# A change to a kernel

A Trainium2 kernel in raw Bass. Each change is traced through the code before it is run; then its result is given, and at the end why.

## The inputs

From the reference program:

~~~python
D_MODEL = 1024
BATCH = 1
SEQ = 512
DEPTH = 2
GRID_W = 64
CTX_LEN = 256
N_MIXERS = 2
N_CONV_LAYERS = (DEPTH + 1) // 2
N_ATTN_LAYERS = DEPTH // 2
CONV_WIDTH = 31
HEAD_DIM = 64
N_HEADS = D_MODEL // HEAD_DIM
N_KV_HEADS = N_HEADS // 4
GQA_GROUP = N_HEADS // N_KV_HEADS
QKV_DIM = (N_HEADS + 2 * N_KV_HEADS) * HEAD_DIM
WINDOW = 128
BLOCK = 128
ROPE_BASE = 10000.0
D_FF = 2816
FFN_CONV_WIDTH = 3
EPS = 1e-6
NEG = -1e30
DEPTH_2 = 1
MIX_WIDTH = D_MODEL
ATTN_HEADS = 6
ATTN_KV_HEADS = 2
ATTN_GROUP = ATTN_HEADS // ATTN_KV_HEADS
ATTN_WIDTH = ATTN_HEADS * HEAD_DIM
ATTN_KV_WIDTH = ATTN_KV_HEADS * HEAD_DIM
BLOCK_Q = 128
N_BUCKETS = 32
MAX_EXACT = N_BUCKETS // 2
MAX_DISTANCE = WINDOW
RWKV_HEADS = 6
RWKV_HEAD_DIM = 64
RWKV_WIDTH = RWKV_HEADS * RWKV_HEAD_DIM
D_DECAY_LORA = 32
D_AAA_LORA = 32
D_MV_LORA = 16
D_GATE_LORA = 64
RWKV_SHIFT_COLS = 3 * RWKV_WIDTH + D_DECAY_LORA + D_AAA_LORA + D_GATE_LORA
MEM_TOKENS = 256
MEM_HEADS = 4
CONV_WIDTH_2 = 3
def setup_inputs(seed=0):
    out = dict(first_inputs(seed))
    for name, value in second_inputs(seed + 1).items():
        if name != "x":
            out[name + "_2"] = value
    return out
def setup_inputs(seed=0):
    import zlib
    import numpy as np
    out = dict(_drawn_inputs(seed))
    spreads = {}
    factors = {'norm1_g': 3.09,
     'conv_b_pw1': 8.0,
     'conv_b_dw': 4.605,
     'conv_ln_g': 2.749,
     'conv_ln_b': 7.936,
     'conv_b_pw2': 4.519,
     'attn_sink': 64.0,
     'ffn_b_dw': 4.151,
     'attn_q_norm_2': 5.678,
     'attn_k_norm_2': 5.225,
     'attn_sinks_2': 41.488,
     'rwkv_w2_2': 8.394,
     'rwkv_k_k_2': 26.946,
     'rwkv_ln_b_2': 33.91,
     'mem_norm_g_2': 6.989,
     'mem_q_norm_2': 8.0,
     'mem_k_norm_2': 8.0,
     'conv_b_2': 11.91,
     'rel_bias_2': 4.381,
     'rwkv_a2_2': 3.026,
     'rwkv_k_a_2': 4.545,
     'rwkv_ln_w_2': 6.387,
     'ffn_norm_g_2': 2.743}
    for name, (base, spread) in spreads.items():
        noise = np.random.default_rng([zlib.crc32(name.encode()), seed]).standard_normal(out[name].shape)
        drawn = base * np.exp(spread * noise) if base else spread * noise
        out[name] = jnp.asarray(drawn.astype(out[name].dtype))
    for name, factor in factors.items():
        out[name] = (out[name] * factor).astype(out[name].dtype)
    return out
~~~

## The kernel

This version passes the check below. Parts that the changes do not touch are left out, as marked.

~~~python
from contextlib import ExitStack
import concourse.bass as bass
from concourse import mybir
import numpy as np
P = 128
D = 1024
KD = D // P
SEQ = 512
CTX = 256
TOK = SEQ + CTX
DFF = 2816
FT = DFF // P
HALF = FT // 2
# ... lines 14 to 19 stand in the diff
KAPPA = float(np.exp(-0.5))
NEG = -1e30
F32 = mybir.dt.float32
# ... lines 23 to 28 left out
def done(n):
    return n + LEAD
# ... lines 31 to 39 left out
COL, _n = {}, 0
for _name, _rows in PARAM_ROWS:
    COL[_name] = _n
    _n += _rows
N_ROWS = _n
PT = -(-N_ROWS // P)
# ... lines 46 to 54 left out
Q0, ROWS_OF, _q = {}, {}, 0
ROWS_AT = []
for _name, _chunks, _rows in STREAMS:
    Q0[_name], ROWS_OF[_name] = _q, _rows
    ROWS_AT += [_rows] * _chunks
    _q += _chunks
N_CHUNKS = dict((s[0], s[1]) for s in STREAMS)
Q_ALL = _q
ADA_FIRST = 2 * D // 256
NORMS = ["n10", "ln", "n20", "n11", "n21"]
NN = {s: i for i, s in enumerate(NORMS)}
def constants():
    eye = np.eye(P, dtype=np.float32)
    ones = np.ones((P, P), np.float32)
# ... lines 69 to 76 left out
    high = np.zeros((P, P), np.float32)
# ... lines 78 to 83 left out
    row, col = (pos // 64).astype(np.float32), (pos % 64).astype(np.float32)
# ... lines 85 to 87 left out
    before = np.where(k >= q, 0.0, NEG).astype(np.float32)
    after = np.where(k <= q, 0.0, NEG).astype(np.float32)
# ... lines 90 to 99 left out
    second = np.concatenate([low, high, anti, tri, mask] + levels, 1)
# ... lines 101 to 112 left out
class Program:
    def __init__(self, nc, ctx, A):
        self.nc, self.A, self.ctx = nc, A, ctx
        base = -(-nc.sbuf_base // 64) * 64
        self.top = base
        def region(nbytes):
            at = self.top
            self.top += -(-nbytes // 64) * 64
            return at
        def at(name, offset, shape, dt=F32):
            return nc.alloc_sbuf_tensor_at(name, [P] + shape, dt, offset=offset)
        self.h = at("h", region(KD * TOK * 4), [KD, TOK])
        r_x = region(2 * KD * TOK * 4)
        self.x_hi = at("x_hi", r_x, [KD, TOK], F32R)
        self.x_lo = at("x_lo", r_x + KD * TOK * 4, [KD, TOK], F32R)
        r_g = region(2 * HALF * TOK * 4)
        self.r_x, self.r_g = r_x, r_g
# ... lines 130 to 144 stand in the diff
        self.sm_neg = at("sm_neg", region(64), [4])
        self.sm_sum = at("sm_sum", region(64), [4])
        self.sm_sink = at("sm_sink", region(64), [4])
        self.sm_den = at("sm_den", region(64), [4])
        self.sm_rd = at("sm_rd", region(64), [4])
        self.nsinks = at("nsinks", region(24 * 4), [24])
        self.cend = at("cend", region(48 * 4), [4, 3, 4])
        self.gn = at("gn", region(6 * 6 * 4), [6, 6])
        self.fmg = at("fmg", region(32), [KD])
        self.mod_rows_at = region(4 * 256 * 4)
        self.mod_rows = at("mod_rows", self.mod_rows_at, [4 * 256])
        r_s = region(8 * TOK * 4)
        self.r_s = r_s
        assert self.top <= nc.sbuf_usable_end, (self.top, nc.sbuf_usable_end)
        ln = TOK * 4
# ... lines 160 to 165 stand in the diff
        self.mod_t = at("mod_t", r_s + 6 * ln, [2, P])
        self.x_rows = at("x_rows", r_g, [6, D])
        self.p_rows = at("p_rows", r_g + 6 * D * 4, [PT, P])
        self.m_rows = at("m_rows", r_s + 12288, [2, D])
        self.rt = at("rt", r_s + 20480, [SEQ])
        self.r1 = at("r1", r_s + 22528, [SEQ])
# ... lines 172 to 182 left out
        self.ada_first = [ada_x[:, i, :, :] for i in range(6)] + [ada_tail[:, i, :, :] for i in range(2)]
        self.ada_ring = [ada_tail[:, i, :, :] for i in range(2)] + [ada_s[:, i, :, :] for i in range(2)]
        self.vp = at("vp", r_g, [KD, self.vw])
        self.cv = at("cv", r_g + KD * self.vw * 4, [KD, TOK])
# ... lines 187 to 221 left out
        self.bias = nxt("bias", [6, 2 * P])
# ... lines 223 to 254 left out
        self.at = at
        self.ps = ctx.enter_context(nc.psum_tensor("ps", [P, 4096], F32))
    def sem(self, name, counting=True):
        return self.ctx.enter_context(self.nc.semaphore(name))
    def pair(self, n, lo=0, hi=TOK):
        return self.ps[:, n * 1024 + lo:n * 1024 + hi]
    def col(self, name, r=0):
        c = COL[name] + r
        return self.prm[:, c:c + 1]
# ... lines 264 to 275 left out
def build(nc, A, out, stop=None):
    with ExitStack() as ctx:
        build_in(nc, ctx, A, out, stop)
def build_in(nc, ctx, A, out, stop):
# ... lines 280 to 285 stand in the diff
    s_ada = [sem(f"s_ada{i}", False) for i in range(ADA_FIRST)]
    s_mod = sem("s_mod", False)
    s_modt = sem("s_modt", False)
    s_ring = [sem(f"s_ring{i}", False) for i in range(4)]
    s_kf = sem("s_kf", False)
    s_mem = sem("s_mem", False)
    s_out = sem("s_out", False)
    hi_ready = sem("hi_ready")
    lo_ready = sem("lo_ready")
    tile_done = sem("tile_done")
    evac = sem("evac")
    ada_used = sem("ada_used")
    start_t = sem("start_t")
    start_c = sem("start_c")
    zero_ready = sem("zero_ready")
    sc_ready = sem("sc_ready")
    mod_rows = sem("mod_rows")
    mod_t = sem("mod_t")
# ... lines 304 to 306 left out
    stat_ready = sem("stat_ready")
# ... lines 308 to 311 left out
    x_ready = sem("x_ready")
    h_ready = sem("h_ready")
    gate_ready = sem("gate_ready")
    v_ready = sem("v_ready")
# ... lines 316 to 321 stand in the diff
    silu_ready = sem("silu_ready")
    prod_ready = sem("prod_ready")
    ghi_ready = sem("ghi_ready")
    g_ready = sem("g_ready")
    f_res = sem("f_res")
    rope_r = sem("rope_r")
    rope_c = sem("rope_c")
    turn_t = sem("turn_t")
    turn_c = sem("turn_c")
    att_s = sem("att_s")
# ... lines 332 to 334 left out
    att_t = sem("att_t")
    att_ea = sem("att_ea")
    att_ed = sem("att_ed")
    att_o = sem("att_o")
# ... lines 339 to 348 left out
    order = ["start", "ada", "n10", "pw1", "ln", "pw2", "n20", "ffn0", "n11", "qkv", "attn", "wo",
             "n21", "ffn1", "final", "mix", "w_in", "mixers", "w_out", "ffn2_norm", "ffn2"]
    if stop:
        order = order[:order.index(stop) + 1]
# ... lines 353 to 357 left out
    q_end = sum(N_CHUNKS[s] for s in used_streams)
# ... lines 359 to 400 left out
    def low_stream(pool, name, first=0, last=None):
        K, q0 = ROWS_OF[name], Q0[name]
        n, full = N_CHUNKS[name], N_CHUNKS[name] // 4
        def one(it, u):
            slot = (q0 + u) % 2
            pool.wait_ge(hi_ready, done(q0 + 4 * it + u + 1))
            pool.tensor_tensor(M.w_lo[:, slot, 0:K * P], M.raw[:, slot, 0:K * P],
                               M.w_hi[:, slot, 0:K * P].bitcast(F32), ALU.subtract).then_inc(lo_ready, 1)
        if last is not None:
            for i in range(first, last):
                one(i // 4, i % 4)
            return
        if full >= 2:
            with pool.Fori(0, full) as it:
                for u in range(4):
                    one(it, u)
        else:
            full = 0
        for i in range(4 * full, n):
            one(i // 4, i % 4)
    def high(act, name, it, u):
        q0 = Q0[name]
        if isinstance(it, int):
            q = q0 + 4 * it + u + 2
            if q >= q_end:
                return
            K = ROWS_AT[q]
        else:
            K = ROWS_OF[name]
        slot = (q0 + u) % 2
        act.wait_ge(s_raw[slot], raw_count(q0, it, u + 2))
        act.wait_ge(tile_done, done(q0 + 4 * it + u + 1))
        act.activation(M.w_hi[:, slot, 0:K * P], M.raw[:, slot, 0:K * P], ACT.Copy).then_inc(hi_ready, 1)
    def high_first(act):
        for q in range(min(2, q_end)):
            act.wait_ge(s_raw[q], 16)
            act.activation(M.w_hi[:, q, 0:ROWS_AT[q] * P], M.raw[:, q, 0:ROWS_AT[q] * P], ACT.Copy)\
                .then_inc(hi_ready, 1)
    LAT, BOTH, MEM = [(0, SEQ)], [(0, SEQ), (SEQ, CTX)], [(SEQ, CTX)]
# ... lines 440 to 446 left out
        slot, pair = (q0 + u) % 2, PW1_PAIR[u] if name == "pw1" else (q0 + u) % 4
# ... lines 448 to 460 left out
    def products(pe, name, it, u, segs, from_g=0):
        chunk_start(pe, name, it, u)
        for n, (t0, tn) in enumerate(segs):
            for k in range(ROWS_OF[name]):
                if from_g and n == 0 and u == 0 and isinstance(it, int) and it == 0:
                    pe.wait_ge(g_ready, done(from_g - HALF + k + 1))
                mm = tile_products(pe, name, u, t0, tn, k)
        mm.then_inc(tile_done, 1)
    LAG = 3
    def first_two(pe, name, segs, norm, between=None):
        for step in range(KD + LAG):
            for u, k in ((0, step), (1, step - LAG)):
# ... lines 473 to 478 left out
                elif u == 0:
                    pe.wait_ge(x_ready, done(8 * NN[norm] + k + 1))
                for t0, tn in segs:
                    mm = tile_products(pe, name, u, t0, tn, k)
                if k == KD - 1:
                    mm.then_inc(tile_done, 1)
                    if u == 0 and between:
                        between()
    def peeled_chunks(eng, n):
        full = (n - 2) // 4
        for u in range(4):
            yield 0, u
        if full >= 3:
            with eng.Fori(1, full) as it:
                for u in range(4):
                    yield it, u
        else:
            full = 1
        for i in range(4 * full, n):
            yield i // 4, i % 4
    def stream_pe(pe, name, segs_of, from_g=0, norm=None, between=None):
        if norm:
            first_two(pe, name, segs_of(0, 0), norm, between)
        for it, u in peeled_chunks(pe, N_CHUNKS[name]) if norm else chunks(pe, N_CHUNKS[name]):
            if norm and isinstance(it, int) and it == 0 and u < 2:
# ... lines 504 to 510 stand in the diff
            if name.endswith("norm_2") and r == 1:
                c = COL[name]
                for half in (0, 1):
                    sp.dma_start(M.p_rows[c % P:c % P + 1, c // P, half * HD:(half + 1) * HD], src)\
                        .then_inc(s_cst, 16)
                continue
            dims = " ".join(f"d{i}" for i in range(len(src.shape)))
# ... lines 518 to 520 left out
            while r0 < r:
                c = COL[name] + r0
                n = min(r - r0, P - c % P)
                sp.dma_start(M.p_rows[c % P:c % P + n, c // P, :], flat[r0:r0 + n, :]).then_inc(s_cst, 16)
# ... lines 525 to 534 stand in the diff
    def ada_load(sp, it, n, layer, column):
        sp.wait_ge(ada_used, done(12 * it + (ADA_FIRST + n - 3)))
        sp.dma_start(M.ada_ring[n % 4], ada_src[:, layer, :, bass.ds(column, 256)]).then_inc(s_ring[n % 4], 16)
    def pw1_sp(sp):
        def w(it, u):
            q0 = Q0["pw1"]
            if 4 * it + u >= 2 if isinstance(it, int) else True:
                sp.wait_ge(lo_ready, done(q0 + 4 * it + u - 1))
# ... lines 543 to 545 left out
            sp.dma_start(M.raw[:, (q0 + u) % 2, 0:KD * P].rearrange("p (k c) -> p k c", c=P),
                         w_src["pw1"][:, :, bass.ds(c, P)]).then_inc(s_raw[(q0 + u) % 2], 16)
# ... lines 548 to 552 left out
        sp.wait_ge(ada_used, done(ADA_FIRST))
        first(0)
        first(1)
        sp.wait_ge(x_ready, done(8))
# ... lines 557 to 561 left out
        with sp.Fori(0, 2) as it:
            for u in range(4):
                w(it + 1, u)
                for n in range(3 * u - 3, 3 * u + 3) if u % 2 else ():
                    ada_load(sp, it + 1, n, 1, sp.snap(it * (12 * 256) + n * 256))
        w(3, 0)
        w(3, 1)
        for n in range(4):
# ... lines 570 to 617 stand in the diff
        pe.wait_ge(mod_rows, done(MOD_GROUPS if second else 2))
        pe.wait_ge(s_modt, 32 if not second else 64)
        for s in (0, 1):
# ... lines 621 to 656 stand in the diff
            dve.tensor_tensor(M.mods[:, lo:hi, s], M.pair(3, s * n + lo, s * n + hi),
                              M.prm[:, COL["ada_b"] + lo:COL["ada_b"] + hi], ALU.add)
    def norm_gains(dve, l, w):
        m0 = 48 * l + 8 * (1 + 3 * w)
        for s in (0, 1):
            c = COL[("norm1_g", "norm2_g")[w]] + 8 * l
            dve.scalar_tensor_tensor(out=M.scg[:, l, w, s, :], in0=M.mods[:, m0:m0 + 8, s], scalar=1.0,
# ... lines 664 to 670 stand in the diff
        norm_gains(dve, 0, 0)
        dve.tensor_tensor(M.fmg[:, :], M.prm[:, COL["final_g"]:COL["final_g"] + KD],
                          M.prm[:, COL["mix_norm_g_2"]:COL["mix_norm_g_2"] + KD], ALU.mult)
        dve.drain().then_inc(mod_ready, 1)
    def ada_rest_dve(dve):
        dve.wait_ge(mod_t, done(2))
# ... lines 677 to 693 left out
    def norm_segs(name):
        w = NORM_W[name]
        if name == "ln":
            return [(0, 0, w)]
        return [(0, 0, SEQ)] + ([(1, SEQ, TOK)] if w == TOK else [])
    def norm_source(eng, name, k):
        if name == "ln":
# ... lines 701 to 707 stand in the diff
    mem_ready = sem("mem_ready")
    mem_t = sem("mem_t")
    def norm_pair(name):
        return 1 if name == "n10" else (NORM_Q[name] + 2) % 4
    def norm_pe(pe, name):
        i, pair, w = NN[name], norm_pair(name), NORM_W[name]
        pe.wait_ge(evac, done(NORM_Q[name]))
        pe.wait_ge(sq_used, done(7 * i + 7))
        for t0, tn in (BOTH if w == TOK else LAT):
            mm = pe.matmul(M.pair(pair, t0, t0 + tn), ones, M.n_t[:, 0, t0:t0 + tn], start=True, stop=True)
        mm.then_inc(stat_ready, 1)
    EARLY = {"pw2": "n20", "down01": "n11", "wo": "n21"}
    def square_act(act, name, k):
        i, w = NN[name], NORM_W[name]
        src = norm_source(act, name, k)
        if k == 0:
            act.wait_ge(x_ready, done(8 * i))
            if name == "n11":
                act.wait_ge(g_ready, done(HALF * 2))
# ... lines 727 to 730 left out
        dst = M.n_sq[:, k % 2, 0:w] if k else M.n_t[:, 0, 0:w]
        act.activation(dst, src, ACT.Square).then_inc(sq_ready, 1)
    def add_square_dve(dve, name, k):
# ... lines 734 to 739 left out
        dve.tensor_tensor(M.n_t[:, 0, 0:w], M.n_sq[:, k % 2, 0:w], M.n_t[:, 0, 0:w], ALU.add).then_inc(sq_used, 1)
# ... lines 741 to 764 left out
            self.high, self.x, self.sq, self.sum = (sem(f"{name}_{x}") for x in ("high", "x", "sq", "sum"))
# ... lines 766 to 770 left out
    mix_stat, mix_t, mix_sd = sem("mix_stat"), sem("mix_t"), sem("mix_sd")
    ffn2_stat, ffn2_sd = sem("ffn2_stat"), sem("ffn2_sd")
    scaled = sem("scaled")
    def parts_act(act, X, k):
        t0, t1 = X.cols
# ... lines 776 to 787 left out
        for n, g in enumerate(X.squares):
            dst = M.n_sq if k else M.n_t
            ins = act.activation(dst[:, n, t0:t1], M.h[:, k, t0:t1], ACT.Square, scale=g(k) if g else 1.0)
        ins.then_inc(X.sq, 1)
    def parts_dve(dve, X, k):
        t0, t1 = X.cols
# ... lines 794 to 801 left out
        for n in range(len(X.squares)):
            ins = dve.tensor_tensor(M.n_t[:, n, t0:t1], M.n_sq[:, n, t0:t1], M.n_t[:, n, t0:t1], ALU.add)
# ... lines 804 to 806 left out
    def mix_stats_pe(pe):
# ... lines 808 to 811 left out
        pe.matmul(odd_bank("w_in", 1, CTX), ones, M.n_t[:, 0, SEQ:TOK], start=True, stop=True).then_inc(mix_stat, 1)
    def mix_stats_act(act):
        act.wait_ge(mix_t, done(1))
        act.activation(M.rt[:, :], M.rt[:, :], ACT.Sqrt, scale=1.0 / D, bias=eps2_col).then_inc(mix_sd, 1)
        act.activation(M.r1[:, :], odd_bank("w_in", 2), ACT.Sqrt, scale=1.0 / D, bias=eps_col)
        act.activation(M.rm[:, :], odd_bank("w_in", 1, CTX), ACT.Sqrt, scale=1.0 / D, bias=eps_col).then_inc(mix_sd, 1)
    def mix_stats_dve(dve):
        dve.wait_ge(mix_stat, done(1))
        dve.tensor_scalar(M.rt[:, :], odd_bank("w_in", 2), EPS, None, ALU.mult)
        dve.drain()
        dve.tensor_tensor(M.rt[:, :], odd_bank("w_in", 3), M.rt[:, :], ALU.add).then_inc(mix_t, 1)
# ... lines 823 to 825 left out
    def ffn2_stats_pe(pe):
        pe.wait_ge(FFN2.sum, done(7))
        pe.matmul(odd_bank("up20", 2), ones, M.n_t[:, 0, 0:SEQ], start=True, stop=True).then_inc(ffn2_stat, 1)
    def ffn2_stats_act(act):
        act.wait_ge(ffn2_stat, done(1))
        act.activation(M.rt[:, :], odd_bank("up20", 2), ACT.Sqrt, scale=1.0 / D, bias=eps_col).then_inc(ffn2_sd, 1)
# ... lines 832 to 835 left out
    def norm_act(act, name):
        i, pair, w = NN[name], norm_pair(name), NORM_W[name]
# ... lines 838 to 840 left out
        act.wait_ge(stat_ready, done(i + 1))
        act.activation(M.n_y[:, 0, 0:w], M.pair(pair, 0, w), ACT.Sqrt, scale=1.0 / D, bias=eps_col)\
            .then_inc(rms_ready, 1)
        if name == "n10":
# ... lines 845 to 850 stand in the diff
            if k >= 2:
                act.wait_ge(x_ready, done(8 * i + k - 1))
            else:
                act.wait_ge(rstd_ready, done(i + 1))
            fn = ACT.Silu if name == "ln" else ACT.Identity
            dst = M.n_y[:, k % 2, :]
            for s, t0, t1 in norm_segs(name):
                scale, shift = scale_of(name, k, s)
                ins = act.activation(dst[:, t0:t1], M.n_t[:, k % 2, t0:t1], fn, scale=scale, bias=shift)
            act.drain()
            act.activation(M.x_hi[:, k, 0:w], M.n_y[:, k % 2, 0:w], ACT.Copy).then_inc(y_ready, 1)
    def norm_dve(dve, name):
        i, pair, w = NN[name], norm_pair(name), NORM_W[name]
# ... lines 864 to 871 left out
        def low(k):
            dve.wait_ge(y_ready, done(8 * i + k + 1))
            dve.tensor_tensor(M.x_lo[:, k, 0:w], M.n_y[:, k % 2, 0:w], M.x_hi[:, k, 0:w].bitcast(F32),
                              ALU.subtract).then_inc(x_ready, 1)
        for k in range(KD):
            src = norm_source(dve, name, k)
            dve.tensor_tensor(M.n_t[:, k % 2, 0:w], M.pair(pair, 0, w), src, ALU.mult).then_inc(t_ready, 1)
            if k:
                low(k - 1)
        low(KD - 1)
    def prime(eng, sems):
# ... lines 883 to 889 stand in the diff
                continue
            c = COL[name]
            n += (c + r - 1) // P - c // P + 1
        return n
    rows_out = M.at("rows_out", M.r_g, [4, D])
    out_t = sem("out_t")
# ... lines 896 to 900 left out
    def finish_pe(pe):
        pe.wait_ge(h_ready, done(H[h_count[order[-1]]]))
        pe.wait_ge(evac, done(q_end))
        pe.wait_ge(x_ready, done(8 * sum(st in NN for st in order)))
        for t in range(SEQ // P):
            for k in range(KD):
                mm = pe.transpose(M.pair(t, k * P, (k + 1) * P), M.h[:, k, t * P:(t + 1) * P], ident)
            mm.then_inc(out_t, 1)
    def finish_dve(dve):
        for t in range(SEQ // P):
            dve.wait_ge(out_t, done(t + 1))
            dve.tensor_copy(M.rows_out_t[:, t, :], M.pair(t, 0, D)).then_inc(out_c, 1)
    def finish_sp(sp):
        for t in range(SEQ // P):
            sp.wait_ge(out_c, done(t + 1))
            sp.dma_start(out[0, t * P:(t + 1) * P, :], M.rows_out_t[:, t, :]).then_inc(s_out, 16)
        sp.wait_ge(s_out, 16 * (SEQ // P))
    M.rows_out_t = rows_out
    eps_col = M.one[:, 0:1]
    eps2_col = M.one[:, 3:4]
# ... lines 921 to 952 stand in the diff
            high(act, "pw1", it, u)
            for g in range(10):
                if group_step(g) == i:
                    layer, column = ((0, 2048 + g * 1024) if g < 3 else (1, (g - 3) * 1024) if g < 9 else (0, 5 * D))
                    group_act(act, g + 2, layer, column)
            if u % 2 == 0:
                continue
            j, slot, pair_g = i // 2, (i // 2) % 2, PW1_PAIR[u]
            act.wait_ge(tile_done, done(Q0["pw1"] + i + 1))
            if j >= 2:
                act.wait_ge(v_ready, done(j - 1))
            act.activation(M.gate[:, slot, :], M.pair(pair_g), ACT.Sigmoid,
                           bias=M.col("conv_b_pw1", j + 8)).then_inc(gate_ready, 1)
# ... lines 966 to 969 left out
    def group_step(g):
        it, c = g // 3, g % 3
# ... lines 972 to 990 stand in the diff
        for k in range(KD):
            dve.scalar_tensor_tensor(out=M.cv[:, k, :], in0=M.pair(pair), scalar=-1.0 / D, in1=M.cv[:, k, :],
                                     op0=ALU.mult, op1=ALU.add).then_inc(cv_cent, 1)
    def pw2_act(act):
        q0 = Q0["pw2"]
        for m in range(8):
            high(act, "pw2", m // 4, m % 4)
            act.wait_ge(tile_done, done(q0 + m + 1))
            for s, (t0, tn) in enumerate(BOTH):
                o = M.pair((q0 + m) % 4, t0, t0 + tn)
                ins = act.activation(o, o, ACT.Identity, scale=M.mods[:, 16 + m, s:s + 1],
                                     bias=M.b2g1[:, s, m:m + 1])
            ins.then_inc(f_res, 1)
            early_act(act, "pw2", m)
        early_act(act, "pw2", 8)
    def pw2_dve(dve):
        q0 = Q0["pw2"]
        for m in range(8):
            dve.wait_ge(f_res, done(m + 1))
            dve.tensor_tensor(M.h[:, m, :], M.pair((q0 + m) % 4), M.h[:, m, :], ALU.add).then_inc(evac, 1)
# ... lines 1011 to 1021 left out
    def up_act(act, b, hf, w):
# ... lines 1023 to 1025 left out
        for it, u in chunks(act, 2 * HALF):
# ... lines 1027 to 1036 left out
            for t, pr, dst in ((0, pa, M.f_a), (1, pb, M.f_b)):
                ins = act.activation(dst[:, slot, 0:w], M.pair(pr, 0, w), ACT.Identity,
# ... lines 1039 to 1045 left out
    def up_dve(dve, b, hf, w):
# ... lines 1047 to 1050 left out
        for it, u in chunks(dve, 2 * HALF):
            if b == 2:
                o = M.pair((q0 + u) % 4, 0, w)
                dve.wait_ge(tile_done, done(q0 + 4 * it + u + 1))
                ins = dve.tensor_tensor(o, o, M.rt[:, :], ALU.mult)
# ... lines 1056 to 1063 left out
            for n, tap in enumerate(t for t in range(3) if SHIFTS[b][t]):
# ... lines 1065 to 1067 left out
                for t, pr, dst in ((0, pa, M.f_a), (1, pb, M.f_b)):
                    for t0, t1 in segs:
                        o0, o1 = (t0 - sh, t1) if sh < 0 else (t0, t1 - sh)
                        ins = dve.scalar_tensor_tensor(
# ... lines 1072 to 1083 left out
        for it, u in chunks(act, N_CHUNKS[name]):
# ... lines 1085 to 1378 left out
        before, after = M.fr[:, 2 * P:3 * P], M.fr[:, 3 * P:4 * P]
# ... lines 1380 to 1466 left out
    T_S = Steps("step_t", [f"head{i}" for i in range(6)] + ["rr", "head6", "head7", "kd", "vt", "mv", "bias"]
                + [f"z{n}" for n in N4] + [f"a{c}" for c in C3] + ["kk0", "bonus0"] + [f"g{c}" for c in C3]
                + ["cum0", "cum1", "cum2", "kk1", "bonus1", "kk2", "bonus2"]
                + [x for n in N4 for x in tensor_steps(n)] + ["x03", "u3", "y3", "yt3"])
# ... lines 1471 to 1481 left out
    P_S = Steps("step_p", [f"lv{e}{gr}{n}" for n in N4 for e in range(1, 7) for gr in (0, 1)])
# ... lines 1483 to 1558 left out
        for it, u in peeled_chunks(pe, 17):
# ... lines 1560 to 1627 left out
        for it, u in peeled_chunks(dve, 17):
# ... lines 1629 to 1847 left out
        at = (6 + hh % 2) * 512 + (hh // 2) * HD
        return M.ps[:, at:at + HD]
    def bank(b, n=384, at=0):
# ... lines 1851 to 1987 left out
    def rw_act(act):
        def x0(n):
            T_S.after(act, f"x0{n}")
            for p in (0, 1):
                ins = act.activation(of_parity(M.x0[:, :], p), heads(bank(6 + p, 192)), ACT.Copy)
# ... lines 1993 to 1999 left out
        def turned(n):
            T_S.after(act, f"yt{n}")
            for c in C3:
                ins = act.activation(M.y1[:, c, :], bank(6, P, c * P), ACT.Identity,
# ... lines 2004 to 2028 left out
        for step in (x0, u, deviation, turned, high_part):
            step(3)
    def rw_dve(dve):
# ... lines 2032 to 2058 left out
        def state_and_variance(n):
            T_S.after(dve, f"y{n}")
            if n < 3:
# ... lines 2062 to 2065 left out
                for c in C3:
                    src = M.z[:, c, :] if n else ps_s[:, c, :]
                    ins = dve.tensor_scalar(M.z[:, c, :], src, M.cend[:, 3, c, n:n + 1], None, ALU.mult)
# ... lines 2069 to 2087 left out
        def gated(n):
            S_S.after(dve, f"yt{n}")
            for c in C3:
                b = M.h[:, 2 * c + n // 2, SEQ + (n % 2) * P:SEQ + (n % 2 + 1) * P]
                dve.tensor_tensor(M.y1[:, c, :], M.y1[:, c, :], b, ALU.add)
            dve.drain()
            V_S.mark(dve.tensor_tensor(M.y1[:, :, :], M.y1[:, :, :], M.pj[:, 0:3, n * P:(n + 1) * P], ALU.mult), f"y3{n}")
        def low_part(n):
            S_S.after(dve, f"hi{n}")
# ... lines 2097 to 2103 stand in the diff
            for gr in (0, 1):
                inv_start(n, gr)
            for e in range(1, 7):
# ... lines 2107 to 2110 left out
        for step in (state_and_variance, normed, gated, low_part):
            step(3)
    def w_out_dve(dve):
        q0 = Q0["w_out"]
        for m in range(8):
            dve.wait_ge(tile_done, done(q0 + m + 1))
            o = M.h[:, m, 0:SEQ]
            dve.tensor_tensor(o, M.pair((q0 + m) % 4, 0, SEQ), o, ALU.add).then_inc(evac, 1)
# ... lines 2119 to 2121 left out
    M.n_param_dma = count_param_dmas()
    block = ctx.enter_context(nc.Block())
    @block.sync
    def _(sp):
        prime(sp, [])
        start_sp(sp)
        for name in used_streams:
            if name == "pw1":
                pw1_sp(sp)
            else:
                load_stream(sp, name)
# ... lines 2133 to 2139 stand in the diff
        pool.memset(M.one[:, 2:3], 0.0)
# ... lines 2141 to 2149 stand in the diff
                V_S.after(pool, "abc2")
                pool.memset(M.m4[:, :, :, :], 0.0).then_inc(zero_ready, 1)
# ... lines 2152 to 2168 stand in the diff
            if st == "mix":
                mix_stats_act(act)
            if st == "ffn2_norm":
# ... lines 2172 to 2197 left out
            if st in ("ffn0", "ffn1", "ffn2"):
                b, w = int(st[3]), TOK if st == "ffn0" else SEQ
                for hf in (0, 1):
                    up_act(act, b, hf, w)
# ... lines 2202 to 2208 stand in the diff
                mean_pe(pe)
            if st in NN:
                norm_pe(pe, st)
# ... lines 2212 to 2310 left out
~~~

## The check

Each version is built for the chip and then run in the instruction-level simulator with its race detector on. The run must end, and the outputs must be finite and agree with the reference within bounds. A version can fail by a data race, a semaphore race, a deadlock, NaN or inf, wrong values, a read of memory that it has not written, or a refusal by the build. The simulator fills memory that was never written with NaN and refuses most reads of bytes that still belong to an earlier tile.

## Change 1, to the kernel above

~~~diff
--- before.py
+++ after.py
@@ -14,6 +14,7 @@
 HD = 64
 TAPS = 31
 PAD = TAPS // 2
+PE_TAPS = 4
 EPS = 1e-6
 GN_EPS = 64e-5
 L2_EPS = 1e-12
@@ -130,15 +131,20 @@
         self.g_hi = at("g_hi", r_g, [HALF, TOK], F32R)
         self.g_lo = at("g_lo", r_g + HALF * TOK * 4, [HALF, TOK], F32R)
         w = HALF * P * 4
-        self.raw = at("raw", region(2 * w), [2, HALF * P])
-        self.w_hi = at("w_hi", region(2 * w), [2, HALF * P], F32R)
+        r_raw, r_whi = region(2 * w), region(2 * w)
+        self.raw = at("raw", r_raw, [2, HALF * P])
+        self.w_hi = at("w_hi", r_whi, [2, HALF * P], F32R)
+        behind_8 = KD * P * 4
+        self.sc32 = at("sc32", r_whi + behind_8, [KD, 32])
+        diag = [at(f"diag{i}", r_raw + i * w + behind_8, [3, P]) for i in (0, 1)]
+        more = at("diag_more", r_whi + w + behind_8, [3, P])
+        self.diag = [[diag[i][:, n, :] for n in range(3)] + [more[:, i, :]] for i in (0, 1)]
         self.w_lo = at("w_lo", region(2 * w), [2, HALF * P], F32R)
         self.prm = at("prm", region(PT * P * 4), [PT * P])
         self.kb = at("kb", region(3 * P * 4), [3 * P])
         self.mods = at("mods", region(96 * 2 * 4), [96, 2])
         self.scg = at("scg", region(64 * 4), [2, 2, 2, KD])
         self.b2g1 = at("b2g1", region(16 * 4), [2, KD])
-        self.sc = at("sc", region(16 * 4), [2 * KD])
         self.sinks = at("sinks", region(24 * 4), [24])
         self.one = at("one", region(32), [8])
         self.sm_max = at("sm_max", region(64), [4])
@@ -160,6 +166,7 @@
         self.n_sq = at("n_sq", r_s, [2, TOK])
         self.n_t = at("n_t", r_s + 2 * ln, [2, TOK])
         self.n_y = at("n_y", r_s + 4 * ln, [2, TOK])
+        self.cv_sum = at("cv_sum", r_s + 5 * ln, [TOK])
         self.f_a = at("f_a", r_s, [2, TOK])
         self.f_b = at("f_b", r_s + 2 * ln, [2, TOK])
         self.gate = at("gate", r_s + 6 * ln, [2, TOK])
@@ -280,6 +287,7 @@
     M = Program(nc, ctx, A)
     sem = M.sem
     ident, ones, head1 = M.kb[:, 0:P], M.kb[:, P:2 * P], M.kb[:, 2 * P:3 * P]
+    s_kb = sem("s_kb", False)
     s_cst = sem("s_cst", False)
     s_rows = sem("s_rows", False)
     s_raw = [sem(f"s_raw{i}", False) for i in range(2)]
@@ -316,6 +324,9 @@
     tap_done = sem("tap_done")
     cv_ready = sem("cv_ready")
     cv_cent = sem("cv_cent")
+    diag_ready = sem("diag_ready")
+    pe_taps = sem("pe_taps")
+    cv_sum = sem("cv_sum")
     mu_ready = sem("mu_ready")
     mid_ready = sem("mid_ready")
     taps_ready = sem("taps_ready")
@@ -504,7 +515,7 @@
                 continue
             products(pe, name, it, u, segs_of(it, u), from_g)
     def start_sp(sp):
-        sp.dma_start(M.kb[:, :], A["k_base"]).then_inc(s_cst, 16)
+        sp.dma_start(M.kb[:, :], A["k_base"]).then_inc(s_kb, 16)
         sp.wait_ge(zero_ready, done(1))
         for name, r in PARAM_ROWS:
             src = A[name]
@@ -525,10 +536,10 @@
                 r0 += n
         sp.dma_start(M.sinks[:, 0:16], A["attn_sink"][0:1, :].to_broadcast([P, 16])).then_inc(s_cst, 16)
         sp.dma_start(M.sinks[:, 16:22], A["attn_sinks_2"][0:1, :].to_broadcast([P, 6])).then_inc(s_cst, 16)
-        sp.dma_start(M.x_rows[:, 0:4, :], A["x"][0].rearrange("(t p) d -> p t d", p=P)).then_inc(s_rows, 16)
-        sp.dma_start(M.x_rows[:, 4:6, :], A["ctx"][0].rearrange("(t p) d -> p t d", p=P)).then_inc(s_rows, 16)
-    cond = M.sc[:, :].rearrange("p (s k) -> p k s", s=2)
     ada_src = A["ada_w"].rearrange("l (kt p) c -> p l kt c", p=P)
+    def rows_load(act):
+        act.dma_start(M.x_rows[:, 0:4, :], A["x"][0].rearrange("(t p) d -> p t d", p=P)).then_inc(s_rows, 16)
+        act.dma_start(M.x_rows[:, 4:6, :], A["ctx"][0].rearrange("(t p) d -> p t d", p=P)).then_inc(s_rows, 16)
     def ada_first_load(act):
         for n in range(ADA_FIRST):
             act.dma_start(M.ada_first[n], ada_src[:, 0, :, n * 256:(n + 1) * 256]).then_inc(s_ada[n], 16)
@@ -570,48 +581,59 @@
             ada_load(sp, 3, n, 0, (ADA_FIRST + 12 + n) * 256)
         for u in (2, 3):
             w(3, u)
+    PRM_BANKS = (6, 7, 4)
     def start_pe(pe):
+        pe.wait_ge(s_kb, 16)
+        pe.wait_ge(s_rows, 32)
+        for k in range(KD):
+            if k >= 3:
+                pe.wait_ge(start_c, done(k - 2))
+            for t in range(6):
+                mm = pe.transpose(M.pair(k % 3, t * P, (t + 1) * P), M.x_rows[:, t, k * P:(k + 1) * P], ident)
+            mm.then_inc(start_t, 1)
         pe.wait_ge(s_cst, 16 * M.n_param_dma)
         for t in range(PT):
-            bank = t // 4
-            mm = pe.transpose(M.ps[:, bank * 512 + (t % 4) * P:bank * 512 + (t % 4 + 1) * P],
-                              M.p_rows[:, t, :], ident)
+            if t == 8:
+                pe.wait_ge(start_c, done(6))
+            at = PRM_BANKS[t // 4] * 512 + t % 4 * P
+            mm = pe.transpose(M.ps[:, at:at + P], M.p_rows[:, t, :], ident)
             if t % 4 == 3 or t == PT - 1:
                 mm.then_inc(start_t, 1)
-        pe.wait_ge(s_rows, 32)
+    def start_act(act):
         for k in range(KD):
-            pair = (k + 2) % 3
-            if k >= 1:
-                pe.wait_ge(start_c, done(k + 1))
-            for t in range(6):
-                mm = pe.transpose(M.pair(pair, t * P, (t + 1) * P), M.x_rows[:, t, k * P:(k + 1) * P], ident)
-            mm.then_inc(start_t, 1)
-    def start_act(act):
-        act.wait_ge(start_t, done(1))
-        act.activation(M.prm[:, 0:512], M.ps[:, 0:512], ACT.Copy).then_inc(start_c, 1)
-        act.wait_ge(start_t, done(2))
-        act.activation(M.prm[:, 512:1024], M.ps[:, 512:1024], ACT.Copy).then_inc(start_c, 1)
-        act.wait_ge(start_t, done(3))
-        act.activation(M.prm[:, 1024:PT * P], M.ps[:, 1024:PT * P], ACT.Copy).then_inc(start_c, 1)
-        act.wait_ge(start_c, done(3))
-        act.activation(M.sc[:, :], M.prm[:, COL["c"]:COL["c"] + 16], ACT.Silu).then_inc(sc_ready, 1)
-        for k in range(KD):
-            act.wait_ge(start_t, done(4 + k))
-            act.activation(M.h[:, k, :], M.pair((k + 2) % 3), ACT.Copy).then_inc(start_c, 1)
+            act.wait_ge(start_t, done(k + 1))
+            act.activation(M.h[:, k, :], M.pair(k % 3), ACT.Copy).then_inc(start_c, 1)
+        for n, bank in enumerate(PRM_BANKS):
+            act.wait_ge(start_t, done(KD + n + 1))
+            w = min(512, PT * P - 512 * n)
+            act.activation(M.prm[:, 512 * n:512 * n + w], M.ps[:, bank * 512:bank * 512 + w], ACT.Copy)\
+                .then_inc(start_c, 1)
+        act.wait_ge(start_c, done(KD + 3))
+        act.wait_ge(zero_ready, done(2))
+        act.activation(M.sc32[:, :, 0:2].rearrange("p k s -> p s k"),
+                       M.prm[:, COL["c"]:COL["c"] + 16].rearrange("p (s k) -> p s k", s=2), ACT.Silu)\
+            .then_inc(sc_ready, 1)
     mod_dram = nc.dram_tensor("mod_scratch", (2, 2 * 6 * D), F32, kind="Internal").ap()
     MOD_GROUPS = 2 + 10
+    def mods_at(g):
+        return (6 + g % 2) * 512 + g // 2 % 2 * 256
     def ada_products(pe, weights, n):
-        c = n // 4
+        g = n // 4
+        if n % 4 == 0 and g >= 2:
+            pe.wait_ge(mod_rows, done(g - 1))
+        at = mods_at(g) + n % 4 // 2 * P
         for k in range(KD):
-            mm = pe.matmul(M.ps[32 * c:32 * c + 2, 3 * 1024 + (n % 4) * 256:3 * 1024 + (n % 4 + 1) * 256],
-                           cond[:, k, :], weights[:, k, :], start=(k == 0), stop=(k == KD - 1),
-                           tile_position=(0, 32 * c))
-        mm.then_inc(ada_used, 1)
+            for q in range(4):
+                mm = pe.matmul(M.ps[32 * q:32 * q + 32, at:at + P], M.sc32[:, k, :],
+                               weights[q // 2][:, k, q % 2 * P:(q % 2 + 1) * P], start=(k == 0), stop=(k == KD - 1),
+                               tile_position=(0, 32 * q))
+        mm.then_inc(ada_used, 2)
     def ada_pe(pe):
         pe.wait_ge(sc_ready, done(1))
-        for n in range(ADA_FIRST):
+        for n in range(0, ADA_FIRST, 2):
             pe.wait_ge(s_ada[n], 16)
-            ada_products(pe, M.ada_first[n], n)
+            pe.wait_ge(s_ada[n + 1], 16)
+            ada_products(pe, M.ada_first[n:n + 2], n)
         turn_mods_pe(pe, 0)
     def turn_mods_pe(pe, second):
         n = 96 if second else 16
@@ -621,36 +643,47 @@
             mm = pe.transpose(M.pair(3, s * n, (s + 1) * n), M.mod_t[0:n, s, :], ident[0:n, 0:n])
         mm.then_inc(mod_t, 1)
     def group_act(act, g, layer, column):
-        c = g if g < 2 else (g - 2) % 3
         act.wait_ge(ada_used, done(4 * g + 4))
-        if g >= 2:
-            act.wait_ge(s_mod, 16 * g)
-        r = slice(32 * c, 32 * c + 2)
-        act.activation(M.mod_rows[r, :], M.ps[r, 3 * 1024:4 * 1024], ACT.Copy).then_inc(mod_rows, 1)
+        if g >= 4:
+            act.wait_ge(s_mod, 64 * (g - 3))
+        rows_ = M.mod_rows[:, g % 4 * 256:(g % 4 + 1) * 256]
+        act.activation(rows_, M.ps[:, mods_at(g):mods_at(g) + 256], ACT.Copy).then_inc(mod_rows, 1)
         act.wait_ge(mod_rows, done(g + 1))
         at = layer * 6 * D + column
-        act.dma_start(mod_dram[:, at:at + 1024], M.mod_rows[r, :]).then_inc(s_mod, 16)
+        dst = mod_dram[:, at:at + 1024].rearrange("s (j q c) -> s q j c", j=2, q=4)
+        for q in range(4):
+            act.dma_start(dst[:, q, :, :], rows_[32 * q:32 * q + 2, :].rearrange("s (j c) -> s j c", j=2))\
+                .then_inc(s_mod, 16)
     def mods_back_act(act, second):
         n = 96 if second else 16
-        act.wait_ge(s_mod, 16 * (MOD_GROUPS if second else 2))
+        act.wait_ge(s_mod, 64 * (MOD_GROUPS if second else 2))
         if second:
             act.wait_ge(v_ready, done(7))
         for s in (0, 1):
             act.dma_start(M.mod_t[0:n, s, :], mod_dram[s:s + 1, 0:n * P].rearrange("o (m p) -> (o m) p", p=P))\
                 .then_inc(s_modt, 16)
+    def taps_pe(pe, j):
+        pe.wait_ge(v_ready, done(j + 1))
+        pe.wait_ge(diag_ready, done(j + 1))
+        for tap in range(PE_TAPS):
+            for t0, t1, at in ((0, SEQ, VLAT), (SEQ, TOK, VCTX)):
+                mm = pe.matmul(M.pair(j % 2, t0, t1), M.diag[j % 2][tap],
+                               M.vp[:, j, at - PAD + tap:at - PAD + tap + t1 - t0], start=(tap == 0),
+                               stop=(tap == PE_TAPS - 1))
+        mm.then_inc(pe_taps, 1)
     def pw1_pe(pe):
         first_two(pe, "pw1", BOTH, "n10")
-        for it, u in peeled_chunks(pe, 16):
-            peeled = isinstance(it, int)
-            if not (peeled and 4 * it + u < 2):
+        for i in range(16):
+            it, u = i // 4, i % 4
+            if i >= 2:
                 products(pe, "pw1", it, u, BOTH)
             if u % 2 == 0:
                 continue
-            for n in range(3 * u - 3, 3 * u + 3) if not peeled or it < 3 else range(4 if u == 1 else 0):
-                if n % 4 == 0:
-                    pe.wait_ge(mod_rows, done(3 * it + n // 4))
-                pe.wait_ge(s_ring[n % 4], 16 * (3 * it + n // 4 + 1))
-                ada_products(pe, M.ada_ring[n % 4], n)
+            for n in range(12 * it + 3 * u - 3, min(12 * it + 3 * u + 3, 40), 2):
+                for m in (n, n + 1):
+                    pe.wait_ge(s_ring[m % 4], 16 * (m // 4 + 1))
+                ada_products(pe, M.ada_ring[n % 4:n % 4 + 2], ADA_FIRST + n)
+            taps_pe(pe, i // 2)
         turn_mods_pe(pe, 1)
     def add_mods(dve, lo, hi, n):
         for s in (0, 1):
@@ -664,7 +697,6 @@
                                      in1=M.prm[:, c:c + 8], op0=ALU.add, op1=ALU.mult)
     def ada_dve(dve):
         dve.wait_ge(mod_t, done(1))
-        dve.wait_ge(start_c, done(3))
         add_mods(dve, 0, 16, 16)
         dve.tensor_scalar(M.nsinks[:, 0:22], M.sinks[:, 0:22], -1.0, None, ALU.mult)
         dve.drain()
@@ -701,7 +733,7 @@
             eng.wait_ge(cv_cent, done(k + 1))
             return M.cv[:, k, 0:TOK]
         if name == "n10":
-            eng.wait_ge(start_c, done(3 + k + 1))
+            eng.wait_ge(start_c, done(k + 1))
         else:
             eng.wait_ge(h_ready, done(H[NORM_H[name]] - 8 + k + 1))
         return M.h[:, k, 0:NORM_W[name]]
@@ -845,6 +877,7 @@
             for g in (0, 1):
                 group_act(act, g, 0, g * 1024)
             mods_back_act(act, 0)
+            high_first(act)
             act.wait_ge(mod_ready, done(1))
         for k in range(KD):
             act.wait_ge(t_ready, done(8 * i + k + 1))
@@ -883,7 +916,7 @@
         for s_ in sems:
             eng.drain().then_inc(s_, LEAD)
     def count_param_dmas():
-        n = 1 + 2
+        n = 2
         for name, r in PARAM_ROWS:
             if name.endswith("norm_2") and r == 1:
                 n += 2
@@ -921,32 +954,37 @@
     gn_eps_col = M.one[:, 1:2]
     zero_col = M.one[:, 2:3]
     VLAT, VCTX = PAD, SEQ + 3 * PAD
+    DVE_TAPS = TAPS - PE_TAPS
+    NEXT_AT = 18
     def pw1_dve(dve):
         q0 = Q0["pw1"]
         cw = COL["conv_w_dw"]
-        for j in range(8):
-            pair = j % 2
+        def gated(j):
             dve.wait_ge(tile_done, done(q0 + 2 * j + 2))
             dve.wait_ge(gate_ready, done(j + 1))
-            dve.wait_ge(zero_ready, done(2))
             for t0, t1, at in ((0, SEQ, VLAT), (SEQ, TOK, VCTX)):
-                ins = dve.scalar_tensor_tensor(out=M.vp[:, j, at:at + t1 - t0], in0=M.pair(pair, t0, t1),
+                ins = dve.scalar_tensor_tensor(out=M.vp[:, j, at:at + t1 - t0], in0=M.pair(j % 2, t0, t1),
                                                scalar=M.col("conv_b_pw1", j), in1=M.gate[:, j % 2, t0:t1],
                                                op0=ALU.add, op1=ALU.mult)
             ins.then_inc(v_ready, 1)
+        dve.wait_ge(zero_ready, done(3))
+        gated(0)
+        for j in range(8):
             dve.wait_ge(v_ready, done(j + 1))
-            for tap in range(TAPS):
+            dve.wait_ge(pe_taps, done(j + 1))
+            for i in range(DVE_TAPS):
+                if i == NEXT_AT and j < 7:
+                    gated(j + 1)
+                tap = PE_TAPS + i
                 for n, (t0, t1, at) in enumerate(((0, SEQ, VLAT), (SEQ, TOK, VCTX))):
                     src = M.vp[:, j, at - PAD + tap:at - PAD + tap + t1 - t0]
                     w = M.prm[:, cw + tap * 8 + j:cw + tap * 8 + j + 1]
-                    o = M.pair(pair, t0, t1)
-                    step = 2 * (TAPS * j + tap) + n
-                    if tap == 0:
-                        ins = dve.tensor_scalar(o, src, w, M.col("conv_b_dw", j), ALU.mult, ALU.add)
-                    else:
+                    o = M.pair(j % 2, t0, t1)
+                    step = 2 * (DVE_TAPS * j + i) + n
+                    if i:
                         dve.wait_ge(tap_done, done(step - 1))
-                        ins = dve.scalar_tensor_tensor(out=o, in0=src, scalar=w, in1=o, op0=ALU.mult, op1=ALU.add)
-                    ins.then_inc(tap_done, 1)
+                    dve.scalar_tensor_tensor(out=o, in0=src, scalar=w, in1=o, op0=ALU.mult, op1=ALU.add)\
+                        .then_inc(tap_done, 1)
     def pw1_act(act):
         for i in range(16):
             it, u = i // 4, i % 4
@@ -972,19 +1010,46 @@
         return 4 * it + (2, 4, 5)[c]
     def copy_conv(act, j):
         pair = j % 2
-        act.wait_ge(tap_done, done(2 * TAPS * (j + 1)))
-        act.activation(M.cv[:, j, :], M.pair(pair), ACT.Copy).then_inc(cv_ready, 1)
+        act.wait_ge(tap_done, done(2 * DVE_TAPS * (j + 1)))
+        act.activation(M.cv[:, j, :], M.pair(pair), ACT.Identity, bias=M.col("conv_b_dw", j)).then_inc(cv_ready, 1)
         act.wait_ge(cv_ready, done(j + 1))
         act.drain().then_inc(evac, 2)
     def mean_pe(pe):
         pair = Q0["pw2"] % 4
-        pe.wait_ge(evac, done(Q0["pw2"]))
-        for k in range(KD):
-            pe.wait_ge(cv_ready, done(k + 1))
-            for t0, tn in BOTH:
-                mm = pe.matmul(M.pair(pair, t0, t0 + tn), ones, M.cv[:, k, t0:t0 + tn],
-                               start=(k == 0), stop=(k == KD - 1))
+        pe.wait_ge(evac, done(Q0["pw2"] - 4))
+        pe.wait_ge(cv_sum, done(6))
+        for t0, tn in BOTH:
+            pe.matmul(M.pair(pair, t0, t0 + tn), ones, M.cv_sum[:, t0:t0 + tn], start=True, stop=False)
+        pe.wait_ge(cv_ready, done(KD))
+        for t0, tn in BOTH:
+            mm = pe.matmul(M.pair(pair, t0, t0 + tn), ones, M.cv[:, KD - 1, t0:t0 + tn], start=False, stop=True)
         mm.then_inc(mu_ready, 1)
+    def diag_pool(pool, j):
+        if j >= 2:
+            pool.wait_ge(pe_taps, done(j - 1))
+        for tap in range(PE_TAPS):
+            c = COL["conv_w_dw"] + tap * 8 + j
+            ins = pool.tensor_scalar(M.diag[j % 2][tap], ident, M.prm[:, c:c + 1], None, ALU.mult)
+        ins.then_inc(diag_ready, 1)
+    def cv_sum_pool(pool, j):
+        if j < 1:
+            return
+        pool.wait_ge(cv_ready, done(j + 1))
+        if j == 1:
+            pool.wait_ge(x_ready, done(8))
+            pool.tensor_tensor(M.cv_sum[:, :], M.cv[:, 0, :], M.cv[:, 1, :], ALU.add).then_inc(cv_sum, 1)
+            return
+        pool.wait_ge(cv_sum, done(j - 1))
+        pool.tensor_tensor(M.cv_sum[:, :], M.cv_sum[:, :], M.cv[:, j, :], ALU.add).then_inc(cv_sum, 1)
+    def pw1_pool(pool):
+        pool.wait_ge(start_c, done(3 + KD))
+        for j in range(8):
+            diag_pool(pool, j)
+            low_stream(pool, "pw1", 2 * j, 2 * j + 2)
+            cv_sum_pool(pool, j - 2)
+        low_stream(pool, "pw2", 0, 2)
+        cv_sum_pool(pool, 6)
+        low_stream(pool, "pw2", 2, 8)
     def mean_dve(dve):
         pair = Q0["pw2"] % 4
         dve.wait_ge(mu_ready, done(1))
@@ -2097,7 +2162,7 @@
             V_S.mark(dve.tensor_tensor(M.x_lo[:, 3:6, n * P:(n + 1) * P], M.y1[:, :, :],
                                        M.x_hi[:, 3:6, n * P:(n + 1) * P].bitcast(F32), ALU.subtract), f"lo{n}")
         of_last = {1: state_and_variance, 2: normed, 3: gated, 4: low_part}
-        dve.wait_ge(zero_ready, done(3))
+        dve.wait_ge(zero_ready, done(4))
         for n in N4:
             for gr in (0, 1):
                 masked(n, gr)
@@ -2133,7 +2198,7 @@
         finish_sp(sp)
     @block.gpsimd
     def _(pool):
-        prime(pool, [P_S.sem, lo_ready, zero_ready])
+        prime(pool, [P_S.sem, lo_ready, zero_ready, diag_ready, cv_sum])
         pool.memset(M.p_rows[:, PT - 1, :], 0.0)
         pool.memset(M.one[:, 0:1], EPS)
         pool.memset(M.one[:, 1:2], GN_EPS)
@@ -2141,9 +2206,9 @@
         pool.memset(M.one[:, 3:4], EPS * EPS)
         pool.memset(M.one[:, 4:8], 0.0)
         pool.drain().then_inc(zero_ready, 1)
-        if "pw1" in order:
-            pool.wait_ge(start_c, done(3 + KD))
-            pool.memset(M.vp[:, :, :], 0.0).then_inc(zero_ready, 1)
+        pool.memset(M.sc32[:, :, :], 0.0).then_inc(zero_ready, 1)
+        pool.wait_ge(start_c, done(3 + KD))
+        pool.memset(M.vp[:, :, :], 0.0).then_inc(zero_ready, 1)
         for name in used_streams:
             if name == "w_out":
                 low_stream(pool, name, 0, 2)
@@ -2152,17 +2217,19 @@
                 rw_pool(pool)
                 low_stream(pool, name, 2, 8)
                 continue
-            low_stream(pool, name)
+            if name == "pw1":
+                pw1_pool(pool)
+            elif name != "pw2":
+                low_stream(pool, name)
     @block.scalar
     def _(act):
         prime(act, [mod_rows, hi_ready, start_c, sc_ready, sq_ready, rms_ready, y_ready, gate_ready, cv_ready,
                     mid_ready, silu_ready, ghi_ready, f_res, mem_ready, MIX.high, MIX.sq, MEMO.high, MEMO.sq, FFN2.high, FFN2.sq, mix_sd,
                     ffn2_sd, turn_c, fr_ready, q_hi, att_p, att_ea, att_h, S_S.sem])
+        rows_load(act)
         ada_first_load(act)
         act.wait_ge(zero_ready, done(1))
         start_act(act)
-        if q_end:
-            high_first(act)
         for st in order:
             if st == "final":
                 tables_act(act)
@@ -2202,7 +2269,7 @@
                     plain_high(act, f"down{b}{hf}")
     @block.tensor
     def _(pe):
-        prime(pe, [mod_t, tile_done, ada_used, start_t, stat_ready, mu_ready, mem_t, out_t, mix_stat, ffn2_stat, rope_r, turn_t, att_s, att_t, att_o, T_S.sem])
+        prime(pe, [pe_taps, mod_t, tile_done, ada_used, start_t, stat_ready, mu_ready, mem_t, out_t, mix_stat, ffn2_stat, rope_r, turn_t, att_s, att_t, att_o, T_S.sem])
         start_pe(pe)
         for st in order:
             if st == "ln":
~~~

### Trace

1. The diff in order.
   - Adds PE_TAPS = 4.
   - Places `sc32`, `diag`, `diag_more` behind 4096 bytes of the `raw`/`w_hi` slots and drops `sc`.
   - Places `cv_sum` at `r_s + 5 * ln`.
   - Adds semaphores s_kb, diag_ready, pe_taps, cv_sum.
   - Moves the kb load to s_kb and the row loads to the scalar queue.
   - Start transposes: h first, prm in banks 6, 7, 4.
   - `ada_products` takes pairs of blocks in four column tiles, with a new `mods_at`.
   - `group_act`: four DMAs per group.
   - `taps_pe` added and `pw1_pe` unrolled.
   - `ada_dve` loses a wait; n10 waits `start_c` k+1; `high_first` moves.
   - DVE keeps 27 taps; bias goes to `copy_conv`; `mean_pe` uses `cv_sum`; Pool gets `pw1_pool`; zero_ready numbering grows by one.

2. Start. `pe.wait_ge(start_c, done(k - 2))` for k = 3 asks for 1, the copy of k = 0 out of pair 0; k = 7 asks for 5, the copy of k = 4. Prm tile 8 goes to bank 4 (pair 2), last used by k = 5; the wait for 6 is that copy. Parameter copies are counts 9, 10, 11, and `done(KD + 3)` before Silu is 11. `count_param_dmas` drops from 3 to 2 because kb left s_cst. DVE lost `start_c` 3, but mod_t follows sc_ready, which follows 11. Each count agrees.

3. Small buffers behind the slots. A slot is 11·512 = 5632 bytes, so 1536 bytes lie behind 4096. `sc32` is 8·32·4 = 1024 and a `diag` is 3·512 = 1536; both fit. pw1 uses 8 rows, so it stays clear. Longer rows come only with later streams, behind tile_done, hi_ready and lo_ready. `sc32` is zeroed by Pool (zero_ready 2) before Silu writes columns 0:2, so all 32 columns are written. Pool's read of `ident` in `diag_pool` is ordered through `start_c` 11, behind PE's wait on s_kb.

4. Modulation products. Does a `start` wipe a neighbour? For a pair, q = 0..3 write partitions 32q..32q+31, each its own quadrant. The Trainium skill's page on PSUM states that a first matmul clears bits per bank and quadrant, not data; only one group is open per quadrant, so this holds. Group 2 goes to bank 6 columns 256..511 after mod_rows 1 (group 0); group 4 returns to column 0 after mod_rows 3. ScalarE reads group g−1 in the other bank. Column order j·512 + q·128 + c matches `(j q c)`. `mod_rows` slots recycle at 64·(g−3): g = 4 waits for 64, and since more than one group's DMAs may be in flight on s_mod, group 1's increments could in principle fill that count before group 0 has landed all its data. This is looked at again at the end.

5. Ring loads. `ada_used` rises by 2. Load n = 4 asks ADA_FIRST+1 = 9, met at 10; n = 5 asks 10; n = 6 asks 11, met at 12. PE's last pair is (38, 39), at it = 3, u = 1, i = 13. So the ring is written and read up to i = 13.

6. Convolution handover. `gated(j+1)` sits at tap index 18 of block j, needing tile_done 2j+4 and gate_ready j+2. Product 2j+2 uses pair (j+1)%2, freed by the copy of j−1, which does not need block j to finish. The call site of `copy_conv` is left out. Tap steps: for j = 0, i = 1, n = 0, step 2 waits for 1, the same segment one tap earlier; the last wait is 2·27·8. Pool's `diag_pool` at j = 2 waits pe_taps 1, the first release of slot 0. On the printed lines no cycle shows.

7. `mean_pe` waits for evac 12, short of block 6's 14, in pair 0. Is that early? `cv_sum` 6 needs cv_ready 7, which is block 6's copy. The order is there.

8. Who else owns the bytes of `cv_sum`? ln = 768·4 = 3072, so it covers r_s + 15360..18432, the second `n_y` slot. The first `cv_sum_pool` write is at Pool trip j = 3, behind `pool.wait_ge(cv_ready, done(2))` and `pool.wait_ge(x_ready, done(8))`. The latter closes `n_y` of n10. But `ada_ring` also holds `ada_s[:, i, :, :]`, i = 0, 1, whose declaration is left out. Its place can be bounded: a block is 8·256·4 = 8192 bytes, two are 16384.

9. Candidate homes for 16384 bytes. `ada_first` has six `ada_x` blocks, 49152 bytes, exactly the size of r_x. r_g is 67584: `vp` needs about 8·(768+60)·4 = 26496 and `cv` 24576, leaving about 16512, room for one pair, `ada_tail`. `w_lo` is 11264, `h` is live, and the other regions are smaller or live. r_s has 24576, with `gate` from 18432 live throughout pw1. The name fits r_s, and so does `sp.wait_ge(x_ready, done(8))`, standing after `first(0)` and `first(1)`: ring slots 2 and 3 must wait until n10 leaves its scratch. So `ada_s` starts somewhere from r_s to r_s + 2048 and its second block ends between 16384 and 18432. Either way it meets `cv_sum` in at least bytes 15360..16384, ring slot 3's k = 7 row.

10. Does anything order the two? Pool writes `cv_sum` once block 1 is copied, at about i = 5 to 7. Slot 3 is loaded for n = 3, 7, ..., 39, each load's own wait being on `ada_used`; PE reads it until i = 13. Pool waits for neither `ada_used` nor `s_ring`, and SP waits for nothing from semaphore `cv_sum`. A slot-3 load issued around n = 23 and the Pool addition for j = 1 touch the same bytes unordered. In value, k = 7 weights or the running sum would also be spoiled.

11. Back to step 4: the s_mod count is a weaker doubt, since four DMAs per group are issued from one queue and the Trainium skill warns that completions are not FIFO. The old code waited for all earlier groups.

12. Weighing: the scratch overlap recurs on every schedule and needs no unusual timing; the s_mod sharing is only possible. A detector meets unordered accesses to SBUF before final values are compared. The forecast is a data race between Pool's `cv_sum` and the ring block, with the caveat that the declaration of `ada_s` is inferred from sizes.

Verdict before the run: it fails with a data race (chance of passing: 22 in 100).

### Result

The version deadlocked.

~~~text
DeadlockException: Deadlock detected!
simulate(): machine quiescent with 54 timeline(s) still parked — deadlock:
  core 0 I-1174: parked on SemWait { wait: SyncWait { sync_type: semaphore, id: 122, ant_name: Some("hi_ready"), wait_mode: sem_ge_imm, wait_value: Some(15), wait_reg: None }, receive_overhead_ns: 35 }
  core 0 I-15385: parked on SemWait { wait: SyncWait { sync_type: semaphore, id: 143, ant_name: Some("gate_ready"), wait_mode: sem_ge_imm, wait_value: Some(11), wait_reg: None }, receive_overhead_ns: 7 }
[cut]
~~~

## Trying a fix

Two waits stay open in the cut message: `hi_ready` 15 and `gate_ready` 11, likely Pool's for chunk 6 and DVE's for block 2 if `LEAD` is 8. In `pw1_sp` ring load 17 stands before `w(1, 2)` and needs `ada_used` 22, so ring pair 12. For that pair `ada_products` has n = 20, g = 5, and the change's wait asks `mod_rows` 4, where 3 sufficed before. Copy 4 is group 3, placed by `group_step` at step 4, behind `high` for chunk 6, which needs `w(1, 2)`: SP, PE and ScalarE form a ring. The bank guard must stay, so the copy must come one step earlier; ring load 29 repeats the cycle. Separately, step 4's `s_mod` doubt is real: `64 * (g - 3)` leaves unordered increments uncounted, so this try counts all earlier groups.

~~~diff
--- before.py
+++ after.py
@@ -646,5 +646,5 @@
         act.wait_ge(ada_used, done(4 * g + 4))
         if g >= 4:
-            act.wait_ge(s_mod, 64 * (g - 3))
+            act.wait_ge(s_mod, 64 * g)
         rows_ = M.mod_rows[:, g % 4 * 256:(g % 4 + 1) * 256]
         act.activation(rows_, M.ps[:, mods_at(g):mods_at(g) + 256], ACT.Copy).then_inc(mod_rows, 1)
@@ -1008,5 +1008,5 @@
     def group_step(g):
         it, c = g // 3, g % 3
-        return 4 * it + (2, 4, 5)[c]
+        return 4 * it + (2, 3, 5)[c]
     def copy_conv(act, j):
         pair = j % 2
~~~

Group 3 is now copied at step 3. Its `ada_used` 16 comes from ring pair 6, which has no `mod_rows` wait, so `mod_rows` 4 is there before pair 12; groups 6 and 9 follow the same pattern. Counting 64 per earlier group needs only DMAs already issued. The main risk is the overlap inferred in steps 8 to 10: `cv_sum` may share bytes with `ada_s`, and this run would then end in a race. Chance of passing: 42 in 100.

The patched version failed with a data race.

~~~text
RaceCondition: Single-core race (core 0)
WRITE(cv_sum_82) without proper synchronization with prior op READ(ada_s_99) which is PE instruction #748, but this WRITE is only synchronized with PE instructions through #717.
Prior Instruction I-5619 :  PE Matmult out=[dt.float32@ps_set+265856:[[4096, 32], [1, 128]]] in=[dt.float32@ada_s_99_set+3840:[[4096, 128], [1, 128]], dt.float32@sc32_56_set+224:[[256, 128], [1, 32]]] start_tensor_calc=False stop_tensor_calc=True tile_size=(128, 32) tile_position=(0, 64) 
Current Instruction I-1179 :  PL TensorTensor wait:S[x_ready]>=16 out=[dt.float32@cv_sum_82_set:[[768, 128], [1, 768]]] in=[dt.float32@cv_101_set:[[6144, 128], [1, 768]], dt.float32@cv_101_set+768:[[6144, 128], [1, 768]]] op=AluOpType.add  update:S[cv_sum]++1
~~~

### A second try, on top of the first

The first fault is gone: the run gets past the deadlock and shows the overlap it hid, which steps 8 to 10 had inferred. PE reads `ada_s` at element 3840 of a 4096-element row, ring slot 3, k = 7. Pool's first addition, waiting for `cv_ready` and then `x_ready` 16, writes `cv_sum` there and knows PE only through #717, not #748. The read at byte 15360 matches `r_s + 5 * ln`, so the ring covers `r_s` to `r_s + 16384`, while ring loads and reads go on until i = 13. Ordering them would hold the sum back past the ring; separate bytes cure it. Between the ring and `gate` at 18432 lie 2048 bytes, the SEQ part exactly. The CTX part, 1024 bytes, fits the 1536 behind eight rows of `w_lo` slot 0.

~~~diff
--- before.py
+++ after.py
@@ -140,5 +140,6 @@
         more = at("diag_more", r_whi + w + behind_8, [3, P])
         self.diag = [[diag[i][:, n, :] for n in range(3)] + [more[:, i, :]] for i in (0, 1)]
-        self.w_lo = at("w_lo", region(2 * w), [2, HALF * P], F32R)
+        r_wlo = region(2 * w)
+        self.w_lo = at("w_lo", r_wlo, [2, HALF * P], F32R)
         self.prm = at("prm", region(PT * P * 4), [PT * P])
         self.kb = at("kb", region(3 * P * 4), [3 * P])
@@ -167,5 +168,5 @@
         self.n_t = at("n_t", r_s + 2 * ln, [2, TOK])
         self.n_y = at("n_y", r_s + 4 * ln, [2, TOK])
-        self.cv_sum = at("cv_sum", r_s + 5 * ln, [TOK])
+        self.cv_sum = [at("cv_sum", r_s + 2 * KD * 256 * 4, [SEQ]), at("cv_sum_ctx", r_wlo + behind_8, [CTX])]
         self.f_a = at("f_a", r_s, [2, TOK])
         self.f_b = at("f_b", r_s + 2 * ln, [2, TOK])
@@ -1019,6 +1020,6 @@
         pe.wait_ge(evac, done(Q0["pw2"] - 4))
         pe.wait_ge(cv_sum, done(6))
-        for t0, tn in BOTH:
-            pe.matmul(M.pair(pair, t0, t0 + tn), ones, M.cv_sum[:, t0:t0 + tn], start=True, stop=False)
+        for (t0, tn), part in zip(BOTH, M.cv_sum):
+            pe.matmul(M.pair(pair, t0, t0 + tn), ones, part[:, :], start=True, stop=False)
         pe.wait_ge(cv_ready, done(KD))
         for t0, tn in BOTH:
@@ -1038,8 +1039,10 @@
         if j == 1:
             pool.wait_ge(x_ready, done(8))
-            pool.tensor_tensor(M.cv_sum[:, :], M.cv[:, 0, :], M.cv[:, 1, :], ALU.add).then_inc(cv_sum, 1)
-            return
-        pool.wait_ge(cv_sum, done(j - 1))
-        pool.tensor_tensor(M.cv_sum[:, :], M.cv_sum[:, :], M.cv[:, j, :], ALU.add).then_inc(cv_sum, 1)
+        else:
+            pool.wait_ge(cv_sum, done(j - 1))
+        for (t0, tn), part in zip(BOTH, M.cv_sum):
+            first = M.cv[:, 0, t0:t0 + tn] if j == 1 else part[:, :]
+            ins = pool.tensor_tensor(part[:, :], first, M.cv[:, j, t0:t0 + tn], ALU.add)
+        ins.then_inc(cv_sum, 1)
     def pw1_pool(pool):
         pool.wait_ge(start_c, done(3 + KD))
~~~

The parts lie outside both ring slots and `gate`, and `x_ready` 16 still closes the old `n_y` reads. Rows beyond eight of `w_lo` come with later streams, behind `tile_done` counts that follow PE's read. One increment per step, on the second addition, keeps the count at 6. The risks are a left-out tensor placed behind `w_lo`, or another fault late in pw1 or ln that the race hid; both weigh less than the confirmed overlap. Chance of passing: 73 in 100.

The patched version passed the check.

The check found no deadlock or race in the patched version; it was not run on a chip. The second message prints `done(8)` on `x_ready` as 16, so `LEAD` is 8, as the first try assumed. The patch cures both faults. "step 4's `s_mod` doubt is real" is too wide: `mods_back_act` waits for 128 before group 4, so uncounted increments matter from group 6. No run tested that hunk alone; it gives up overlap between groups' DMAs. Issuing `w(it + 1, 2)` before the ring loads might also serve, so "the copy must come one step earlier" is too strong. The second try's "so the ring covers `r_s` to `r_s + 16384`" does not follow from the message: `ada_s` is declared on left-out lines, and the reported read meets the old `cv_sum` for every start that step 9 allows.

## Why change 1 failed

A wait must be supplied by work that does not itself stand behind that wait, on any queue. The kernel before the change had `high` first too, but used three column groups, so PE asked for one copy fewer, met at trip 2. `mods_at` has two banks and needs one more.

The second fault's rule: scratch bytes are free only after their last reader, and two users need an order between them. Before the change no running sum lay in the ring's bytes while the ring was in use.

The Trainium skill lists unsatisfiable waits as a hang cause, so a chip would hang too (not run).

The trace in hindsight. Step 5 failed. It checked that `ada_used` reaches the numbers asked, but not what stands behind those waits on the SP queue. Step 6 then said "no cycle shows" after examining only the convolution. Step 4 saw the `mod_rows` waits as buffer protection and never asked which ACT trip supplies them; the printed `group_step` and `high` answer that.

Step 12's "on every schedule" is also wrong. Before the patch Pool stopped, likely at chunk 6, ahead of `cv_sum_pool(pool, 1)`, so the overlap was not reached. Steps 8 and 10 held: the second run showed the race that they forecast, once the deadlock was gone. Step 9 left the start of `ada_s` open from `r_s` to `r_s + 2048`. With any start but `r_s`, the ring would also meet the new place of the sum at `r_s + 16384`, so it is the pass that supports a start at `r_s`.

Step 4's example for the shared `s_mod` count, group 4, is covered by the earlier wait in `mods_back_act`. Step 11 left the doubt open; from group 6 on, increments of groups still in flight are ordered neither after the wait nor after the counted ones.

To carry over. When a change adds a wait or raises its count, as by shortening a buffer ring, follow the wait to its producer's place in that engine's program, and list what that engine and the loading queue wait on before reaching it.
